# A change to a kernel

A Trainium2 kernel in raw Bass. Each change is traced through the code before it is run; then its result is given, and at the end why.

## The inputs

From the reference program:

~~~python
D_MODEL = 1024
BATCH = 1
SEQ = 512
DEPTH = 1
CHUNK = 64
Q_BLOCK = 128
N_HEADS = 8
HEAD_DIM = 64
ATTN_WIDTH = N_HEADS * 2 * HEAD_DIM
POOL_WINDOWS = (2, 4, 8, 16)
POOL_GROUP = 128
N_POOL_GROUPS = len(POOL_WINDOWS)
POOL_WIDTH = N_POOL_GROUPS * POOL_GROUP
IN_WIDTH = 3 * ATTN_WIDTH + POOL_WIDTH
N_BRANCHES = 2
N_BUCKETS = 32
MAX_DISTANCE = 128
MEM_LEN = 256
X_HEADS = 4
X_HEAD_DIM = D_MODEL // X_HEADS
N_EXPERTS = 32
TOP_K = 4
D_FF = D_MODEL
SWIGLU_ALPHA = 1.702
SWIGLU_LIMIT = 7.0
MOE_BLOCK = 128
EPS = 1e-6
kernel_name = "hybrid_diffattn_pool_moe_chunk_causal"
_drawn_inputs = setup_inputs
def setup_inputs(seed: int = 0) -> dict:
    key = jax.random.key(seed)
    ks = iter(jax.random.split(key, 40))
    L = DEPTH
    f32 = jnp.float32
    def nrm(shape, scale):
        return jax.random.normal(next(ks), shape, f32) * scale
    def gain(shape):
        return 1.0 + nrm(shape, 0.05)
    return {
        "x": nrm((BATCH, SEQ, D_MODEL), 1.0),
        "mem": nrm((BATCH, MEM_LEN, D_MODEL), 1.0),
        "norm_mix_g": gain((L, D_MODEL)),
        "w_in": nrm((L, D_MODEL, IN_WIDTH), D_MODEL ** -0.5),
        "lambda_q1": nrm((L, HEAD_DIM), 0.1),
        "lambda_k1": nrm((L, HEAD_DIM), 0.1),
        "lambda_q2": nrm((L, HEAD_DIM), 0.1),
        "lambda_k2": nrm((L, HEAD_DIM), 0.1),
        "rel_bias": nrm((N_BUCKETS, N_HEADS), 0.5),
        "subln_g": gain((L, 2 * HEAD_DIM)),
        "w_attn_up": nrm((L, ATTN_WIDTH, D_MODEL), ATTN_WIDTH ** -0.5),
        "pool_mix": nrm((L, N_POOL_GROUPS, POOL_GROUP, POOL_GROUP), POOL_GROUP ** -0.5),
        "pool_scale": 1.0 + nrm((L, POOL_WIDTH), 0.1),
        "w_pool_up": nrm((L, POOL_WIDTH, D_MODEL), POOL_WIDTH ** -0.5),
        "w_gate": nrm((L, D_MODEL, N_BRANCHES * D_MODEL), D_MODEL ** -0.5),
        "b_gate": nrm((L, N_BRANCHES * D_MODEL), 0.1),
        "w_out": nrm((L, D_MODEL, D_MODEL), D_MODEL ** -0.5),
        "norm_x_g": gain((L, D_MODEL)),
        "norm_mem_g": gain((L, D_MODEL)),
        "w_xq": nrm((L, D_MODEL, D_MODEL), D_MODEL ** -0.5),
        "w_xkv": nrm((L, D_MODEL, 2 * D_MODEL), D_MODEL ** -0.5),
        "w_xo": nrm((L, D_MODEL, D_MODEL), D_MODEL ** -0.5),
        "norm_ffn_g": gain((L, D_MODEL)),
        "w_router": nrm((L, D_MODEL, N_EXPERTS), D_MODEL ** -0.5),
        "b_router": nrm((L, N_EXPERTS), 0.01),
        "w_gu": nrm((L, N_EXPERTS, D_MODEL, 2 * D_FF), D_MODEL ** -0.5),
        "b_gu": nrm((L, N_EXPERTS, 2 * D_FF), 0.01),
        "w_down": nrm((L, N_EXPERTS, D_FF, D_MODEL), D_FF ** -0.5),
        "b_down": nrm((L, N_EXPERTS, D_MODEL), 0.01),
        "final_norm_g": gain((D_MODEL,)),
    }
def setup_inputs(seed=0):
    import zlib
    import numpy as np
    out = dict(_drawn_inputs(seed))
    spreads = {}
    factors = {'norm_x_g': 4.396, 'b_gu': 8.0, 'b_down': 8.0}
    for name, (base, spread) in spreads.items():
        noise = np.random.default_rng([zlib.crc32(name.encode()), seed]).standard_normal(out[name].shape)
        drawn = base * np.exp(spread * noise) if base else spread * noise
        out[name] = __import__('jax').numpy.asarray(drawn.astype(out[name].dtype))
    for name, factor in factors.items():
        out[name] = (out[name] * factor).astype(out[name].dtype)
    return out
~~~

## The kernel

This version passes the check below. Parts that the changes do not touch are left out, as marked.

~~~python
import math
from contextlib import ExitStack
import concourse.bass as bass
from concourse import mybir
from concourse.alu_op_type import AluOpType as ALU
F32 = mybir.dt.float32
F32R = mybir.dt.float32r
BF16 = mybir.dt.bfloat16
I32 = mybir.dt.int32
U32 = mybir.dt.uint32
ACT = mybir.ActivationFunctionType
AX = mybir.AxisListType
P = 128
D = 1024
KT = D // P
T = 512
TT = T // P
HEADS = 8
HD = 64
WINDOWS = (2, 4, 8, 16)
PAD = 16
CHUNK = 64
MEM = 256
# ... lines 24 to 26 left out
CAP = 96
EXTRA = T * TOPK // CAP
BLOCKS = E + EXTRA + 1
EPS = 1e-6
LAM_INIT = 0.8 - 0.6 * math.exp(0.0)
RELW = 640
NEG = -1e30
LIMIT = 7.0
ALPHA = 1.702
RING = 4
RAWS = 6
FIRST = 3
QTS = (0, 3, 1, 2)
# ... lines 40 to 48 stand in the diff
class Chunk:
    def __init__(self, name, c, index, first_unit, units, emptier, order):
        self.name, self.c, self.index = name, c, index
        self.first_unit, self.units = first_unit, units
        self.end_unit = first_unit + units
        self.emptier = emptier
# ... lines 55 to 61 stand in the diff
            chunks.append(Chunk(name, c, len(chunks), unit, units, emptier, emptied[emptier]))
            unit += units
            emptied[emptier] += 1
    return chunks, unit
# ... lines 66 to 71 stand in the diff
    n = abs(rel)
    large = min(8 + sum(n * n >= 64 * 2 ** j for j in range(1, 9)), 15)
    return (16 if rel > 0 else 0) + (n if n < 8 else large)
# ... lines 75 to 84 left out
def vec_column(name):
    at = 0
    for n, rows in VEC_ROWS:
        if n == name:
            return at
        at += rows
    raise KeyError(name)
def build(nc, A, out):
    with ExitStack() as ctx:
        def at(name, kb, shape, dt=F32):
            return nc.alloc_sbuf_tensor_at(name, shape, dt, offset=SB0 + int(kb * KB))
        small_at = [204 * KB]
        def small(name, shape, dt=F32):
            size = 4 if dt != BF16 else 2
            for n in shape[1:]:
                size *= n
            here = small_at[0]
            small_at[0] += (size + 31) // 32 * 32
            assert SB0 + small_at[0] <= 229344, name
            return nc.alloc_sbuf_tensor_at(name, shape, dt, offset=SB0 + here)
        def sem(name):
            return ctx.enter_context(nc.semaphore(name))
# ... lines 107 to 109 left out
        whi = at("whi", 32, [P, RING, UW], F32R)
        wlo = at("wlo", 64, [P, RING, UW], F32R)
        hThi = at("hThi", 96, [P, KT, T], F32R)
        hTlo = at("hTlo", 112, [P, KT, T], F32R)
# ... lines 114 to 121 left out
        hfT = at("hfT", 112, [P, KT, T])
        x_raw = at("x_raw", 128, [P, TT, D])
# ... lines 124 to 130 stand in the diff
        X = at("X", 160, [P, TT, D])
        kxT = at("kxT", 128, [P, KT, MEM])
# ... lines 133 to 137 left out
        relbias = at("relbias", 184, [P, 2, T])
        zexp = at("zexp", 188, [P, 2, 2, T])
        wts = at("wts", 196, [P, 2, T])
        wtsT = at("wtsT", 200, [P, 2, 4, P])
# ... lines 142 to 172 left out
        ident = small("ident", [P, P])
        ones = small("ones", [P, P], BF16)
        lower = small("lower", [P, P], BF16)
        vecT = small("vecT", [P, 53])
# ... lines 177 to 186 stand in the diff
        def later(name, shape, dt=F32):
            size = 4 if dt != BF16 else 2
# ... lines 189 to 238 left out
        relrow = at("relrow", 147, [P, E, HEADS])
        first16 = at("first16", 198.5, [P, 4, PAD])
        poolw = at("poolw", 200, [P, 4, P])
        ps = ctx.enter_context(nc.psum_tensor("ps", [P, 8, 512], F32))
# ... lines 243 to 247 left out
        hi_done, lo_done, unit_used = sem("hi_done"), sem("lo_done"), sem("unit_used")
        act_emptied, dve_emptied = sem("act_emptied"), sem("dve_emptied")
        x_in = [sem(f"x_in{t}") for t in range(TT)]
        vecs_in, lam_in, rel_in, first_in, poolw_in, mem_in, x_again, wr_in = (
            sem(n) for n in ("vecs_in", "lam_in", "rel_in", "first_in", "poolw_in", "mem_in", "x_again", "wr_in"))
        gains_in, braw_in = sem("gains_in"), sem("braw_in")
        const_step, const_ready = sem("const_step"), sem("const_ready")
        chain = sem("chain")
        vec_ps, vec_ready = sem("vec_ps"), sem("vec_ready")
        sq_done, norm_ready, turned, turn_hi, turn_lo = (
            sem(n) for n in ("sq_done", "norm_ready", "turned", "turn_hi", "turn_lo"))
        lam_dots, lam_exp = sem("lam_dots"), sem("lam_exp")
        biasrep_ready, biasrep_out = sem("biasrep_ready"), sem("biasrep_out")
        bias_in, bias_masked = sem("bias_in"), sem("bias_masked")
        pool_ready, pool_ps, mix_ready, mix_hi, mix_lo = (
            sem(n) for n in ("pool_ready", "pool_ps", "mix_ready", "mix_hi", "mix_lo"))
# ... lines 264 to 270 stand in the diff
        bias3_ready, hf_ready, hf_stored, hfT_ps, hfT_ready = (
            sem(n) for n in ("bias3_ready", "hf_ready", "hf_stored", "hfT_ps", "hfT_ready"))
        rl_ps, top_sub, top_exp, chosen_ready, rank_ps, count_ps, dest_ready, ctl_ready = (
            sem(n) for n in ("rl_ps", "top_sub", "top_exp", "chosen_ready", "rank_ps", "count_ps", "dest_ready",
                             "ctl_ready"))
        table_zeroed, table_filled, table_in = sem("table_zeroed"), sem("table_filled"), sem("table_in")
        late_const = sem("late_const")
        out_first, xo_first = sem("out_first"), sem("xo_first")
        rlT_ps, rlT_ready = sem("rlT_ps"), sem("rlT_ready")
        first_sel_ready, first_ps, first_ready = sem("first_sel_ready"), sem("first_ps"), sem("first_ready")
        zeros_ready = sem("zeros_ready")
# ... lines 282 to 286 left out
        glu_ready, gu_read, sig_ready, t_ready, hid_ready, a_turned, a_hi, a_ready = (
            sem(n) for n in ("glu_ready", "gu_read", "sig_ready", "t_ready", "hid_ready", "a_turned",
                             "a_hi", "a_ready"))
        rows_zeroed, ycur_ready, gate_ready = sem("rows_zeroed"), sem("ycur_ready"), sem("gate_ready")
        y_copied, y_added, moe_done = sem("y_copied"), sem("y_added"), sem("moe_done")
        part_in = [sem(f"part_in{t}") for t in range(TT)]
        fin_sq, fin_ready, out_stored = sem("fin_sq"), sem("fin_ready"), sem("out_stored")
# ... lines 294 to 296 left out
        W = {"q": (A["w_in"][0], 0), "k": (A["w_in"][0], D), "v": (A["w_in"][0], 2 * D), "u": (A["w_in"][0], 3 * D),
             "g0": (A["w_gate"][0], 0), "ya": (A["w_attn_up"][0], 0), "g1": (A["w_gate"][0], D),
             "yb": (A["w_pool_up"][0], 0), "xk": (A["w_xkv"][0], 0), "xv": (A["w_xkv"][0], D),
# ... lines 300 to 306 stand in the diff
            dense_loads = DENSE_UNITS // RING if m % RAWS < RING else 0
            return 16 * (dense_loads + m // RAWS + 1)
        @block.sync
        def _(sp):
# ... lines 311 to 313 left out
            def dense_unit(u):
                ch, half = UNITS[u]
                w, col = W[ch.name]
# ... lines 317 to 319 left out
                dst = raw[:, u % RING, :].rearrange("p (k n) -> p k n", k=4)
# ... lines 321 to 365 left out
        def _(pool):
# ... lines 367 to 369 left out
            pool.wait_ge(const_step, 2)
# ... lines 371 to 374 left out
            pool.dma_start(relrow[:, :, :].rearrange("p b h -> p (b h)"), A["rel_bias"].rearrange(
                "(a b) h -> a (b h)", a=1).broadcast_to([P, E * HEADS])).then_inc(rel_in, 16)
            for n, name in enumerate(("lambda_q1", "lambda_k1", "lambda_q2", "lambda_k2")):
                pool.dma_start(lamrow[:, n, :], A[name][0:1, :].broadcast_to([P, HD])).then_inc(lam_in, 16)
            pool.dma_start(first16[:, :, :].rearrange("p g t -> p (g t)"), A["first_means"].broadcast_to([P, 4 * PAD])
                           ).then_inc(first_in, 16)
# ... lines 381 to 386 stand in the diff
            pool.wait_ge(biasrep_ready, len(BUCKET_RUNS))
# ... lines 388 to 400 stand in the diff
            pool.wait_ge(mix_hi, 4)
            for t in range(MEM // P):
                pool.dma_start(mem_raw[:, t, :], A["mem"][0, t * P:(t + 1) * P, :]).then_inc(mem_in, 16)
            pool.wait_ge(unit_used, OF["xv"][-1].end_unit)
# ... lines 405 to 410 left out
            pool.dma_start(gain_ffn[:, :], A["norm_ffn_g"][0:1, :].broadcast_to([P, D])).then_inc(gains_in, 16)
# ... lines 412 to 427 left out
                   allow_small_or_imprecise_dtypes=True).then_inc(late_const, 1)
            g.iota(iota_s[:, :], [[1, CAP]], base=0, channel_multiplier=0,
# ... lines 430 to 439 stand in the diff
            def gather(block_column, copied, turned_before):
                pool.wait_ge(table_in, 16)
# ... lines 442 to 445 left out
                pool.wait_ge(idx_copied, copied)
                g.indirect_dma_start(out=xg[:, :], out_offset=None, in_=hf_rows,
# ... lines 448 to 454 stand in the diff
            def add_rows(block_column, ready, before=None):
                if before is not None:
# ... lines 457 to 463 left out
                g.indirect_dma_start(out=moe_rows, out_offset=bass.IndirectOffsetOnAxis(ap=ycur[:, 0:1], axis=0),
                                     in_=ybuf[:, :], in_offset=None, compute_op=ALU.add).then_inc(y_added, 16)
# ... lines 466 to 523 left out
        def _(act):
            s = nc.scalar
            prepared = [0]
            def prep(u):
                act.wait_ge(raw_landed[u % RING], landed(u))
                if u >= RING:
                    act.wait_ge(unit_used, u - RING + 1)
                s.activation(whi[:, u % RING, :], raw[:, u % RING, :], ACT.Copy).then_inc(hi_done, 1)
            def prep_to(end):
                while prepared[0] < min(end, DENSE_UNITS + RING):
                    prep(prepared[0])
                    prepared[0] += 1
# ... lines 536 to 545 left out
            def read_chunk(ch, tile, last=4, extra=None, held_back=0):
                act.wait_ge(unit_used, ch.end_unit)
                if extra:
                    act.wait_ge(*extra)
                for i in range(last):
                    ins = tile(i, ps[:, ch.bank + i, :])
                ins.then_inc(act_emptied, 1)
                prep_to(ch.end_unit + RING - held_back)
# ... lines 554 to 557 left out
            for t in range(TT):
# ... lines 559 to 561 left out
                s.activation(junk0[:, :], x_raw[:, t, :], ACT.Square, accum_out=stat[:, NORM_X, t:t + 1]
                             ).then_inc(sq_done, 1)
            prep_to(2)
            act.wait_ge(vec_ready, 1)
            turn_evac(0, OF["u"][0].bank, hThi, vec_column("norm_mix_g"))
# ... lines 567 to 587 stand in the diff
                    kb = QTS[st % TT] + 1
# ... lines 589 to 607 stand in the diff
            act.dma_start(moe_rows[T:, :], zeros[0:CAP, :]).then_inc(rows_zeroed, 16)
# ... lines 609 to 619 stand in the diff
            act.wait_ge(mem_in, 16 * (MEM // P))
            act.wait_ge(rows_zeroed, 16 * (TT + 2))
            squares(NORM_MEM, range(MEM // P), lambda t: mem_raw[:, t, :], junk_mem[:, :])
            def gate1_evac(ch):
                read_chunk(ch, lambda i, b: s.activation(
                    gate1[:, 4 * ch.c + i, :], b, ACT.Sigmoid,
                    bias=vecT[:, bg + 8 + 4 * ch.c + i:bg + 8 + 4 * ch.c + i + 1]))
            gate1_evac(OF["g1"][0])
            mg = vec_column("norm_mem_g")
            for k in range(KT):
                act.wait_ge(turned, KT + k // 2 * 2 + 2)
                s.activation(mThi[:, k, :], ps[:, OF["mt"][0].bank + k // 2, k % 2 * MEM:(k % 2 + 1) * MEM], ACT.Copy,
                             scale=vecT[:, mg + k:mg + k + 1]).then_inc(turn_hi, 1)
# ... lines 633 to 755 left out
        def _(dve):
# ... lines 757 to 759 left out
            def link(ins):
                links[0] += 1
                ins.then_inc(chain, 1)
                dve.wait_ge(chain, links[0])
            def prep_to(end):
                while prepared[0] < min(end, DENSE_UNITS + RING):
                    u = prepared[0]
                    dve.wait_ge(hi_done, u + 1)
                    v_.tensor_tensor(wlo[:, u % RING, :], raw[:, u % RING, :], whi[:, u % RING, :].bitcast(F32),
                                     ALU.subtract).then_inc(lo_done, 1)
                    prepared[0] += 1
            def rstd(sums, width):
                n = sums.shape[-1]
                y, t = newton[:, 0, 0:n], newton[:, 1, 0:n]
                link(v_.tensor_scalar(sums, sums, 1.0 / width, EPS, ALU.mult, ALU.add))
                link(v_.tensor_scalar(y.bitcast(I32), sums.bitcast(I32), -0.5, float(0x5F3759DF), ALU.mult, ALU.add))
                for step in range(3):
                    link(v_.scalar_tensor_tensor(out=t, in0=y, scalar=-0.5, in1=y, op0=ALU.mult, op1=ALU.mult))
                    link(v_.tensor_tensor(t, t, sums, ALU.mult))
                    link(v_.scalar_tensor_tensor(out=sums if step == 2 else y, in0=t, scalar=1.5, in1=y, op0=ALU.add,
                                                 op1=ALU.mult))
            def norm(which, tiles, dst, src):
                dve.wait_ge(sq_done, SQ_BEFORE[which] + tiles[-1] + 1)
                rstd(stat[:, which, tiles[0]:tiles[-1] + 1], D)
                for t in tiles:
                    v_.tensor_scalar(dst(t), src(t), stat[:, which, t:t + 1], None, ALU.mult).then_inc(norm_ready, 1)
            def turn_evac(turn, base, hi, lo, gcol, ks=range(KT)):
                for k in ks:
                    dve.wait_ge(turn_hi, KT * turn + k + 1)
                    v_.scalar_tensor_tensor(out=lo[:, k, :], in0=ps[:, (base + k) % 8, :], scalar=vecT[:, gcol + k:gcol + k + 1],
                                            in1=hi[:, k, :].bitcast(F32), op0=ALU.mult, op1=ALU.subtract
                                            ).then_inc(turn_lo, 1)
# ... lines 792 to 798 stand in the diff
            prep_to(2)
            turn_evac(0, OF["u"][0].bank, hThi, hTlo, vec_column("norm_mix_g"), range(KT // 2, KT))
# ... lines 801 to 815 left out
            for g, w in enumerate(WINDOWS):
# ... lines 817 to 831 left out
                link(v_.scalar_tensor_tensor(out=mixT[:, g, :], in0=padded[cur][:, PAD:], scalar=1.0 / w,
                                             in1=padded[0][:, PAD:], op0=ALU.mult, op1=ALU.subtract))
                link(v_.tensor_tensor(tmp[:, PAD:2 * PAD], padded[cur][:, PAD:2 * PAD], first16[:, g, :], ALU.mult))
# ... lines 835 to 841 stand in the diff
                v_.tensor_scalar(mixT[:, g, :], ps[:, OF["pm"][0].bank + g, :], vecT[:, pcol + g:pcol + g + 1], None,
# ... lines 843 to 894 stand in the diff
                    ins = v_.tensor_tensor(c, ps[:, ch.bank + i, :], c, ALU.mult)
                ins.then_inc(dve_emptied, 1)
                prep_to(ch.end_unit + RING)
            dve.wait_ge(dve_emptied, OF["ya"][-1].emptied)
# ... lines 899 to 1125 left out
            for t in range(0, TT, 2):
                dve.wait_ge(sq_done, 3 * TT + 2 + t + 2)
                rstd(stat[:, NORM_OUT, t:t + 2], D)
                for tt in (t, t + 1):
                    v_.scalar_tensor_tensor(out=fin[:, tt, :], in0=X[:, tt, :],
                                            scalar=stat[:, NORM_OUT, tt:tt + 1], in1=gain_out[:, :],
                                            op0=ALU.mult, op1=ALU.mult).then_inc(fin_ready, 1)
        @block.tensor
        def _(pe):
            t_ = nc.tensor
            def split_product(dst, first, second, start, stop):
                t_.matmul(dst, first[0], second[0], start=start, stop=False)
# ... lines 1138 to 1144 stand in the diff
                free_banks(ch)
                kts = 4 * ch.units
                for half in range(ch.units):
                    u = ch.first_unit + half
                    if ready:
                        pe.wait_ge(ready[0], ready[1][half])
                    pe.wait_ge(lo_done, u + 1)
                    for kk in range(4):
                        k = 4 * half + kk
                        for i in range(tiles):
                            if feature_major:
                                col = kk * 512 + i * P
                                first = (whi[:, u % RING, col:col + P], wlo[:, u % RING, col:col + P])
                                second = (act_hi[:, k, 0:n], act_lo[:, k, 0:n])
                                dst = ps[:, ch.bank + i, 0:n]
                            else:
                                first = (act_hi[:, k, i * P:(i + 1) * P], act_lo[:, k, i * P:(i + 1) * P])
                                second = (whi[:, u % RING, kk * 512:kk * 512 + 512],
                                          wlo[:, u % RING, kk * 512:kk * 512 + 512])
                                dst = ps[:, ch.bank + i, :]
                            mm = split_product(dst, first, second, k == 0, k == kts - 1)
                    mm.then_inc(unit_used, 1)
            def dense_by_tokens(chunks, act_hi, act_lo, first_done):
                for half, ch in enumerate(chunks):
                    free_banks(ch)
                    for c in range(2):
                        for j in range(2):
# ... lines 1172 to 1174 left out
                            for kk in range(4):
                                k = 4 * j + kk
                                for i in range(2):
                                    tok_ = slice((2 * half + i) * P, (2 * half + i + 1) * P)
                                    mm = split_product(
# ... lines 1180 to 1186 left out
            def turn(base, src, ready, before, done, second=None):
                for pair in range(2):
                    for k0 in (0, KT // 2):
                        if pair == 0 and k0 and second is not None:
                            pe.wait_ge(*second)
                        for t in (2 * pair, 2 * pair + 1):
                            pe.wait_ge(ready, before + t + 1)
                            for k in range(k0, k0 + KT // 2):
                                tr = t_.transpose(ps[:, (base + k) % 8, t * P:(t + 1) * P],
                                                  src[t][:, k * P:(k + 1) * P], ident[:, :])
                                if t == TT - 1:
                                    tr.then_inc(done, 1)
            pe.wait_ge(const_ready, 2)
            pe.wait_ge(vecs_in, 16 * len(VEC_ROWS))
            t_.transpose(ps[:, 6, 0:53], vecs[:, :], ident[0:53, 0:53]).then_inc(vec_ps, 1)
            pe.wait_ge(vec_ready, 1)
            turn(OF["u"][0].bank, [x_raw[:, t, :] for t in range(TT)], norm_ready, 0, turned)
# ... lines 1204 to 1265 stand in the diff
            for t in range(MEM // P):
                pe.wait_ge(norm_ready, TT + t + 1)
                for k in range(KT):
                    tr = t_.transpose(ps[:, mt.bank + k // 2, k % 2 * MEM + t * P:k % 2 * MEM + (t + 1) * P],
                                      mem_raw[:, t, k * P:(k + 1) * P], ident[:, :])
                    if t == MEM // P - 1:
                        tr.then_inc(turned, 1)
# ... lines 1273 to 1287 left out
            def cross_logits(st):
                h, qt = st // TT, st % TT
# ... lines 1290 to 1325 left out
            ROUTER, TURNED = OF["xo"][0].bank, OF["xo"][0].bank + 1
# ... lines 1327 to 1443 left out
~~~

## The check

Each version is built for the chip and then run in the instruction-level simulator with its race detector on. The run must end, and the outputs must be finite and agree with the reference within bounds. A version can fail by a data race, a semaphore race, a deadlock, NaN or inf, wrong values, a read of memory that it has not written, or a refusal by the build. The simulator fills memory that was never written with NaN and refuses most reads of bytes that still belong to an earlier tile.

## Change 1, to the kernel above

~~~diff
--- before.py
+++ after.py
@@ -40,9 +40,10 @@
 UW = 2048
 KB = 1024
 SB0 = 16512
-GROUPS = [("u", 1, 2, "dve"), ("q", 2, 2, "act"), ("k", 2, 2, "act"), ("v", 2, 2, "act"),
+GROUPS = [("u", 1, 2, "dve"), ("q", 1, 2, "act"), ("k", 1, 2, "act"), ("v", 1, 2, "act"),
           ("pm", 1, 0, "dve"),
-          ("g0", 2, 2, "act"), ("ya", 2, 2, "dve"), ("g1", 1, 2, "act"), ("mt", 1, 0, "dve"),
+          ("q", 1, 2, "fill"), ("k", 1, 2, "fill"), ("v", 1, 2, "fill"),
+          ("g0", 2, 2, "fill"), ("ya", 2, 2, "dve"), ("g1", 1, 2, "act"), ("mt", 1, 0, "dve"),
           ("g1", 1, 2, "act"), ("yb", 2, 1, "dve"),
           ("xk", 2, 2, "act"), ("xv", 2, 2, "act"), ("out", 2, 2, "dve"), ("xq", 2, 2, "act"),
           ("xo", 2, 2, "dve")]
@@ -55,7 +56,7 @@
         self.emptied = order + 1
         self.bank = 4 * (index % 2)
 def plan_chunks():
-    chunks, unit, emptied = [], 0, {"act": 0, "dve": 0}
+    chunks, unit, emptied = [], 0, {"act": 0, "dve": 0, "fill": 0}
     for name, n, units, emptier in GROUPS:
         for _ in range(n):
             c = sum(ch.name == name for ch in chunks)
@@ -66,6 +67,17 @@
 CHUNKS, DENSE_UNITS = plan_chunks()
 assert DENSE_UNITS % RING == 0
 OF = {name: [c for c in CHUNKS if c.name == name] for name, *_ in GROUPS}
+FILL = OF["q"][1:] + OF["k"][1:] + OF["v"][1:] + OF["g0"]
+TILE_MMS = 3 * KT
+CHUNK_MMS = 4 * TILE_MMS
+STEPS = HEADS * TT
+def filled(it):
+    if it >= STEPS + 2:
+        return CHUNK_MMS * len(FILL)
+    return min(17 * max(min(it + 1, 17), 0) + 9 * max(it - 16, 0), CHUNK_MMS * len(FILL))
+def unit_filled(u):
+    n = u - FILL[0].first_unit
+    return CHUNK_MMS * (n // 2) + (3 * TILE_MMS + TILE_MMS // 2 if n % 2 == 0 else CHUNK_MMS)
 VEC_ROWS = (("norm_mix_g", 8), ("norm_x_g", 8), ("norm_mem_g", 8), ("norm_ffn_g", 8), ("b_gate", 16),
             ("pool_scale", 4), ("subln_g", 1))
 def bucket(rel):
@@ -124,7 +136,7 @@
         qa = at("qa", 128, [P, HEADS, T])
         branch = at("branch", 128, [P, KT, T])
         kT = at("kT", 144, [P, HEADS, T])
-        v = at("v", 160, [P, TT, D])
+        v = at("v", 160, [P, HEADS, TT, P])
         aThi = at("aThi", 144, [P, HEADS, T], F32R)
         aTlo = at("aTlo", 160, [P, HEADS, T], F32R)
         gate1 = at("gate1", 144, [P, KT, T])
@@ -177,10 +189,13 @@
         wr = small("wr", [P, KT, E])
         stat = small("stat", [P, 5, 4])
         lam4 = small("lam4", [P, 8])
-        att = small("att", [P, 2, 8])
+        att = small("att", [P, 8, 8])
         asq = small("asq", [P, P])
         ssa = small("ssa", [P, HEADS * TT])
-        newton = small("newton", [P, 2, HEADS * TT])
+        newton = small("newton", [P, 2, 4])
+        aeps = small("aeps", [P, HEADS * TT])
+        ascale = small("ascale", [P, HEADS * TT])
+        mhalf = small("mhalf", [P, 1])
         gsub = lam4[:, 5:6]
         xst = small("xst", [P, 4, 4])
         late = [196 * KB]
@@ -264,7 +279,11 @@
         logits_ps, z_ready, neg_ready, exp_ready, w_ready, wT_ps, wT_ready, av_ps, av_read, asq_ready = (
             sem(n) for n in ("logits_ps", "z_ready", "neg_ready", "exp_ready", "w_ready", "wT_ps", "wT_ready",
                              "av_ps", "av_read", "asq_ready"))
-        a_normed, aT_ps, aT_hi, aT_lo = (sem(n) for n in ("a_normed", "aT_ps", "aT_hi", "aT_lo"))
+        asum_ready = sem("asum_ready")
+        aeps_ready, ascale_ready, aT_ps, aT_hi, aT_lo = (
+            sem(n) for n in ("aeps_ready", "ascale_ready", "aT_ps", "aT_hi", "aT_lo"))
+        tile_filled, tile_emptied, gate0_ready = sem("tile_filled"), sem("tile_emptied"), sem("gate0_ready")
+        rel_negated = sem("rel_negated")
         merged_f, merged_h, merged_l = sem("merged_f"), sem("merged_h"), sem("merged_l")
         xl_ps, xneg, xexp, xp_ready, xpT_ps, xpT_ready, xo_ps, xo_hi, xo_lo = (
             sem(n) for n in ("xl_ps", "xneg", "xexp", "xp_ready", "xpT_ps", "xpT_ready", "xo_ps", "xo_hi", "xo_lo"))
@@ -300,7 +319,6 @@
              "out": (A["w_out"][0], 0), "xq": (A["w_xq"][0], 0), "xo": (A["w_xo"][0], 0)}
         UNITS = [(ch, h) for ch in CHUNKS for h in range(ch.units)]
         MAIN, TAIL = DENSE_UNITS - 4, DENSE_UNITS
-        STEPS = HEADS * TT
         def landed(u):
             return 16 * (u // RING + 1)
         def moe_landed(m):
@@ -381,6 +399,8 @@
             pool.dma_start(poolw[:, :, :], A["pool_mix"][0].rearrange("g c d -> c g d")).then_inc(poolw_in, 16)
             pool.dma_start(wr[:, :, :], A["w_router"][0].rearrange("(k p) e -> p k e", p=P)).then_inc(wr_in, 16)
             pool.wait_ge(rel_in, 16)
+            g.tensor_scalar(relrow[:, :, :], relrow[:, :, :], -1.0, None, ALU.mult).then_inc(rel_negated, 1)
+            pool.wait_ge(rel_negated, 1)
             for b, c0, c1 in BUCKET_RUNS:
                 g.tensor_copy(biasrep[:, :, c0:c1], relrow[:, b, :].unsqueeze(2).broadcast_to([P, HEADS, c1 - c0])
                               ).then_inc(biasrep_ready, 1)
@@ -388,13 +408,35 @@
             pool.dma_start(bias_rows.rearrange("h p c -> p h c"), biasrep[:, :, :]).then_inc(biasrep_out, 16)
             pool.wait_ge(biasrep_out, 16)
             pool.wait_ge(sq_done, TT)
-            for h in range(HEADS):
-                if h >= 2:
-                    pool.wait_ge(z_ready, 2 * TT * (h - 1))
+            def load_bias(h):
                 src = bass.AP(tensor=bias_rows.tensor, offset=h * P * RELW + P - 1, ap=[[RELW - 1, P], [1, T]])
                 pool.dma_start(relbias[:, h % 2, :], src).then_inc(bias_in, 16)
+            def mask_bias(h):
                 pool.wait_ge(bias_in, 16 * (h + 1))
-                g.memset(relbias[0:CHUNK, h % 2, T - CHUNK:T], NEG).then_inc(bias_masked, 1)
+                g.memset(relbias[0:CHUNK, h % 2, T - CHUNK:T], -NEG).then_inc(bias_masked, 1)
+            g.memset(mhalf[:, :], -0.5).then_inc(const_step, 1)
+            pool.wait_ge(const_step, 3)
+            load_bias(0)
+            mask_bias(0)
+            load_bias(1)
+            mask_bias(1)
+            for st in range(STEPS):
+                pool.wait_ge(exp_ready, 2 * st + 2)
+                g.tensor_scalar(aeps[:, st:st + 1], att[:, st % 8, 4:5], att[:, st % 8, 4:5], 2 * HD * EPS, ALU.mult,
+                                ALU.mult).then_inc(aeps_ready, 1)
+                pool.wait_ge(aeps_ready, st + 1)
+                pool.wait_ge(asq_ready, st + 1)
+                g.tensor_tensor(aeps[:, st:st + 1], aeps[:, st:st + 1], ssa[:, st:st + 1], ALU.add
+                                ).then_inc(asum_ready, 1)
+                pool.wait_ge(asum_ready, st + 1)
+                g.tensor_tensor(ascale[:, st:st + 1], aeps[:, st:st + 1], mhalf[:, :], ALU.pow
+                                ).then_inc(ascale_ready, 1)
+                h = (st + 3) // TT + 1
+                if st % TT == 1 and h < HEADS:
+                    pool.wait_ge(z_ready, 2 * TT * (h - 1))
+                    load_bias(h)
+                if st % TT == 3 and h < HEADS:
+                    mask_bias(h)
             pool.wait_ge(av_ps, STEPS)
             g.memset(zeros[:, :], 0.0).then_inc(zeros_ready, 1)
             pool.wait_ge(mix_lo, 4)
@@ -430,10 +472,10 @@
                    allow_small_or_imprecise_dtypes=True).then_inc(late_const, 1)
             g.memset(pick[:, :], 1.0).then_inc(const_step, 1)
             for n in range(3):
-                pool.wait_ge(const_step, 4 + n)
+                pool.wait_ge(const_step, 5 + n)
                 g.affine_select(out=pick[E * n:E * n + E, :], in_=pick[E * n:E * n + E, :], compare_op=ALU.is_equal,
                                 fill=0.0, base=0, pattern=[[-1, E]], channel_multiplier=1).then_inc(const_step, 1)
-            pool.wait_ge(const_step, 7)
+            pool.wait_ge(const_step, 8)
             pool.wait_ge(late_const, 7)
             pool.dma_start(slot_table.rearrange("(s b) a -> s (b a)", b=BLOCKS), empty[:, :, :].rearrange("s b a -> s (b a)")
                            ).then_inc(table_zeroed, 16)
@@ -448,7 +490,7 @@
                                      in_offset=bass.IndirectOffsetOnAxis(ap=idx_cur[:, :], axis=0)
                                      ).then_inc(gathered, 16)
             def select(sel, e, ready, biased=None, used=None):
-                pool.wait_ge(const_step, 7)
+                pool.wait_ge(const_step, 8)
                 if used is not None:
                     pool.wait_ge(biased, used)
                 g.tensor_copy(sel[:, 0:CAP], pick[:, bass.ds(e, 1)].broadcast_to([3 * E, CAP])).then_inc(ready, 1)
@@ -567,21 +609,38 @@
             act.wait_ge(lam_dots, 1)
             s.activation(lam4[:, 2:4], lam4[:, 0:2], ACT.Exp).then_inc(lam_exp, 1)
             prep_to(OF["u"][0].end_unit + RING)
-            for ch in OF["q"]:
-                read_chunk(ch, lambda i, b: s.activation(qa[:, 4 * ch.c + i, :], b, ACT.Copy, scale=HD ** -0.5))
+            read_chunk(OF["q"][0], lambda i, b: s.activation(qa[:, i, :], b, ACT.Copy, scale=-HD ** -0.5))
             act.wait_ge(biasrep_out, 16)
-            for ch in OF["k"]:
-                read_chunk(ch, lambda i, b: s.activation(kT[:, 4 * ch.c + i, :], b, ACT.Copy))
-            for ch in OF["v"]:
-                read_chunk(ch, lambda i, b: s.activation(v[:, i, ch.c * 512:ch.c * 512 + 512], b, ACT.Copy),
-                           held_back=2 * ch.c)
+            read_chunk(OF["k"][0], lambda i, b: s.activation(kT[:, i, :], b, ACT.Copy))
+            read_chunk(OF["v"][0], lambda i, b: s.activation(
+                v[:, 0:4, i, :], b.rearrange("p (h d) -> p h d", h=4), ACT.Copy))
+            def read_tile(n):
+                if n % 4 == 3:
+                    act.wait_ge(unit_used, FILL[n // 4].end_unit)
+                else:
+                    act.wait_ge(tile_filled, 3 * (n // 4) + n % 4 + 1)
+                i, b = n % 4, ps[:, 6 + n % 2, :]
+                if n < 4:
+                    s.activation(qa[:, 4 + i, :], b, ACT.Copy, scale=-HD ** -0.5).then_inc(tile_emptied, 1)
+                elif n < 8:
+                    s.activation(kT[:, 4 + i, :], b, ACT.Copy).then_inc(tile_emptied, 1)
+                elif n < 12:
+                    s.activation(v[:, 4:8, i, :], b.rearrange("p (h d) -> p h d", h=4), ACT.Copy
+                                 ).then_inc(tile_emptied, 1)
+                else:
+                    act.wait_ge(aT_ps, n - 12 + 1)
+                    s.activation(branch[:, n - 12, :], b, ACT.Copy).then_inc(tile_emptied, 1)
+            def turn_head(h):
+                act.wait_ge(aT_ps, h + 1)
+                s.activation(aThi[:, h, :], ps[:, 5, :], ACT.Copy, scale=gsub).then_inc(aT_hi, 1)
+            read = 0
             for it in range(STEPS + 4):
                 if it < STEPS:
                     n = P * (QTS[it % TT] + 1)
-                    act.wait_ge(neg_ready, it + 1)
+                    act.wait_ge(z_ready, 2 * it + 2)
                     for m in range(2):
-                        s.activation(zexp[:, it % 2, m, 0:n], zexp[:, it % 2, m, 0:n], ACT.Exp,
-                                     bias=att[:, it % 2, 2 + m:3 + m], accum_out=att[:, it % 2, 4 + m:5 + m]
+                        s.activation(zexp[:, it % 2, m, 0:n], zexp[:, it % 2, m, 0:n], ACT.Exp, scale=-1.0,
+                                     bias=att[:, it % 8, m:m + 1], accum_out=att[:, it % 8, 4 + m:5 + m]
                                      ).then_inc(exp_ready, 1)
                 st = it - 1
                 if 0 <= st < STEPS:
@@ -589,19 +648,29 @@
                     act.wait_ge(wT_ps, st + 1)
                     if st >= 2:
                         act.wait_ge(av_ps, st - 1)
-                    s.activation(wtsT[:, st % 2, 0:kb, :], ps[:, 4 + st % 2, 0:kb * P].rearrange(
+                    s.activation(wtsT[:, st % 2, 0:kb, :], ps[:, 2, 0:kb * P].rearrange(
                         "p (k q) -> p k q", k=kb), ACT.Copy).then_inc(wT_ready, 1)
-                st = it - 4
+                st = it - 3
                 if 0 <= st < STEPS:
-                    h, qt = st // TT, QTS[st % TT]
-                    act.wait_ge(av_read, st + 1)
+                    act.wait_ge(av_ps, st + 1)
                     if st > 0:
                         act.wait_ge(asq_ready, st)
-                    s.activation(asq[:, :], qa[:, h, qt * P:(qt + 1) * P], ACT.Square,
-                                 accum_out=ssa[:, TT * h + qt:TT * h + qt + 1]).then_inc(asq_ready, 1)
-            for h in range(HEADS):
-                act.wait_ge(aT_ps, h + 1)
-                s.activation(aThi[:, h, :], ps[:, (OF["g0"][0].bank + h) % 8, :], ACT.Copy, scale=gsub).then_inc(aT_hi, 1)
+                    s.activation(asq[:, :], ps[:, 3 + st % 2, 0:P], ACT.Square, accum_out=ssa[:, st:st + 1]
+                                 ).then_inc(asq_ready, 1)
+                if it % TT == 0 and it >= 2 * TT:
+                    turn_head(it // TT - 2)
+                while read < 4 * len(FILL) and filled(it - 1) >= TILE_MMS * (read + 1):
+                    read_tile(read)
+                    read += 1
+                while prepared[0] < FILL[-1].end_unit + RING and filled(it - 2) >= unit_filled(prepared[0] - RING):
+                    prep(prepared[0])
+                    prepared[0] += 1
+            turn_head(HEADS - 1)
+            bg = vec_column("b_gate")
+            for k in range(KT):
+                act.wait_ge(tile_emptied, 12 + k + 1)
+                s.activation(branch[:, k, :], branch[:, k, :], ACT.Sigmoid, bias=vecT[:, bg + k:bg + k + 1]
+                             ).then_inc(gate0_ready, 1)
             act.wait_ge(zeros_ready, 1)
             for t in range(TT):
                 act.dma_start(moe_rows[t * P:(t + 1) * P, :], zeros[:, :]).then_inc(rows_zeroed, 16)
@@ -609,11 +678,7 @@
             act.dma_start(hf_rows[T:, :], zeros[0:CAP, :]).then_inc(rows_zeroed, 16)
             for i in range(4):
                 s.activation(mixhi[:, i, :], mixT[:, i, :], ACT.Copy).then_inc(mix_hi, 1)
-            prep_to(OF["v"][-1].end_unit + RING)
-            bg = vec_column("b_gate")
-            for ch in OF["g0"]:
-                read_chunk(ch, lambda i, b: s.activation(
-                    branch[:, 4 * ch.c + i, :], b, ACT.Sigmoid, bias=vecT[:, bg + 4 * ch.c + i:bg + 4 * ch.c + i + 1]))
+            prep_to(FILL[-1].end_unit + RING)
             for ch in OF["ya"]:
                 act.wait_ge(dve_emptied, ch.emptied)
                 prep_to(ch.end_unit + RING)
@@ -792,7 +857,8 @@
             dve.wait_ge(vec_ps, 1)
             link(v_.tensor_copy(vecT[:, :], ps[:, 6, 0:53]))
             sub = vec_column("subln_g")
-            v_.tensor_scalar(gsub, vecT[:, sub:sub + 1], 1.0 - LAM_INIT, None, ALU.mult).then_inc(vec_ready, 1)
+            v_.tensor_scalar(gsub, vecT[:, sub:sub + 1], (1.0 - LAM_INIT) * math.sqrt(2 * HD), None, ALU.mult
+                             ).then_inc(vec_ready, 1)
             norm(NORM_X, range(TT), lambda t: x_raw[:, t, :], lambda t: x_raw[:, t, :])
             prep_to(1)
             turn_evac(0, OF["u"][0].bank, hThi, hTlo, vec_column("norm_mix_g"), range(KT // 2))
@@ -835,7 +901,7 @@
                 v_.tensor_tensor(mixT[:, g, 0:PAD], tmp[:, PAD:2 * PAD], padded[0][:, PAD:2 * PAD],
                                  ALU.subtract).then_inc(pool_ready, 1)
                 dve.wait_ge(pool_ready, g + 1)
-            prep_to(OF["v"][-1].end_unit + RING - 2)
+            prep_to(OF["v"][0].end_unit + RING - 2)
             pcol = vec_column("pool_scale")
             for g in range(4):
                 dve.wait_ge(pool_ps, g + 1)
@@ -843,52 +909,52 @@
                                  ALU.mult).then_inc(mix_ready, 1)
             dve.wait_ge(mix_ready, 4)
             v_.memset(newton[:, 0, 0:1], 0.0).then_inc(dve_emptied, 1)
-            for it in range(STEPS + 3):
+            prep_to(OF["v"][0].end_unit + RING)
+            def turn_head(h):
+                dve.wait_ge(aT_hi, h + 1)
+                v_.scalar_tensor_tensor(out=aTlo[:, h, :], in0=ps[:, 5, :], scalar=gsub,
+                                        in1=aThi[:, h, :].bitcast(F32), op0=ALU.mult, op1=ALU.subtract
+                                        ).then_inc(aT_lo, 1)
+            for it in range(STEPS + 4):
                 if it < STEPS:
-                    h, qt, b = it // TT, QTS[it % TT], it % 2
-                    n = P * (qt + 1)
+                    h, b, n = it // TT, it % 2, P * (QTS[it % TT] + 1)
+                    if it >= 2:
+                        dve.wait_ge(w_ready, it - 1)
                     dve.wait_ge(logits_ps, it + 1)
                     dve.wait_ge(bias_masked, h + 1)
                     for m in range(2):
-                        v_.tensor_tensor_reduce(zexp[:, b, m, 0:n], ps[:, 2 * b + m, 0:n], relbias[:, h % 2, T - n:T],
-                                                1.0, -3e38, ALU.add, ALU.max, att[:, b, m:m + 1]).then_inc(z_ready, 1)
-                    dve.wait_ge(z_ready, 2 * it + 2)
-                    v_.tensor_scalar(att[:, b, 2:4], att[:, b, 0:2], -1.0, None, ALU.mult).then_inc(neg_ready, 1)
+                        v_.tensor_tensor_reduce(zexp[:, b, m, 0:n], ps[:, m, 0:n], relbias[:, h % 2, T - n:T],
+                                                1.0, 3e38, ALU.add, ALU.min, att[:, it % 8, m:m + 1]
+                                                ).then_inc(z_ready, 1)
+                st = it - 4
+                if 0 <= st < STEPS:
+                    h, qt = st // TT, QTS[st % TT]
+                    dve.wait_ge(ascale_ready, st + 1)
+                    v_.tensor_scalar(qa[:, h, qt * P:(qt + 1) * P], ps[:, 3 + st % 2, 0:P], ascale[:, st:st + 1], None,
+                                     ALU.mult).then_inc(av_read, 1)
                 st = it - 1
                 if 0 <= st < STEPS:
-                    b, n = st % 2, P * (QTS[st % TT] + 1)
+                    b, n, a = st % 2, P * (QTS[st % TT] + 1), st % 8
                     dve.wait_ge(exp_ready, 2 * st + 2)
-                    link(v_.reciprocal(att[:, b, 6:8], att[:, b, 4:6]))
-                    link(v_.tensor_scalar(zexp[:, b, 1, 0:n], zexp[:, b, 1, 0:n], att[:, b, 7:8], lam4[:, 4:5],
+                    link(v_.reciprocal(att[:, a, 6:7], att[:, a, 5:6]))
+                    link(v_.tensor_scalar(att[:, a, 7:8], att[:, a, 6:7], att[:, a, 4:5], lam4[:, 4:5],
                                           ALU.mult, ALU.mult))
                     if st >= 2:
                         dve.wait_ge(wT_ps, st - 1)
-                    v_.scalar_tensor_tensor(out=wts[:, b, 0:n], in0=zexp[:, b, 0, 0:n], scalar=att[:, b, 6:7],
-                                            in1=zexp[:, b, 1, 0:n], op0=ALU.mult, op1=ALU.add).then_inc(w_ready, 1)
-                    dve.wait_ge(w_ready, st + 1)
-                st = it - 3
-                if 0 <= st < STEPS:
-                    h, qt = st // TT, QTS[st % TT]
-                    dve.wait_ge(av_ps, st + 1)
-                    v_.tensor_copy(qa[:, h, qt * P:(qt + 1) * P], ps[:, 6 + st % 2, 0:P]).then_inc(av_read, 1)
-            dve.wait_ge(asq_ready, STEPS)
-            rstd(ssa[:, :], 2 * HD)
-            for h in range(HEADS):
-                o = qa[:, h, :].rearrange("p (q d) -> p q d", q=TT)
-                v_.tensor_tensor(o, o, ssa[:, h * TT:(h + 1) * TT].unsqueeze(2).broadcast_to([P, TT, P]),
-                                 ALU.mult).then_inc(a_normed, 1)
-            for h in range(HEADS):
-                dve.wait_ge(aT_hi, h + 1)
-                v_.scalar_tensor_tensor(out=aTlo[:, h, :], in0=ps[:, (OF["g0"][0].bank + h) % 8, :], scalar=gsub,
-                                        in1=aThi[:, h, :].bitcast(F32), op0=ALU.mult, op1=ALU.subtract
-                                        ).then_inc(aT_lo, 1)
+                    v_.scalar_tensor_tensor(out=wts[:, b, 0:n], in0=zexp[:, b, 1, 0:n], scalar=att[:, a, 7:8],
+                                            in1=zexp[:, b, 0, 0:n], op0=ALU.mult, op1=ALU.add).then_inc(w_ready, 1)
+                if it % TT == 1 and it > 2 * TT:
+                    turn_head(it // TT - 2)
+                while prepared[0] < FILL[-1].end_unit + RING and filled(it - 3) >= unit_filled(prepared[0] - RING):
+                    prep_to(prepared[0] + 1)
+            turn_head(HEADS - 1)
             for i in range(4):
                 dve.wait_ge(mix_hi, i + 1)
                 v_.tensor_tensor(mixlo[:, i, :], mixT[:, i, :], mixhi[:, i, :].bitcast(F32),
                                  ALU.subtract).then_inc(mix_lo, 1)
-            prep_to(OF["g0"][-1].end_unit + RING)
+            prep_to(FILL[-1].end_unit + RING)
             for ch in OF["ya"]:
-                dve.wait_ge(act_emptied, OF["g0"][ch.c].emptied)
+                dve.wait_ge(gate0_ready, 4 * ch.c + 4)
                 dve.wait_ge(unit_used, ch.end_unit)
                 for i in range(4):
                     c = branch[:, 4 * ch.c + i, :]
@@ -1138,7 +1204,10 @@
                 t_.matmul(dst, first[0], second[1], start=False, stop=False)
                 return t_.matmul(dst, first[1], second[0], start=False, stop=stop)
             def free_banks(ch):
-                if ch.index >= 2:
+                if ch.name == "ya":
+                    pe.wait_ge(av_read, STEPS)
+                    pe.wait_ge(tile_emptied, 4 * len(FILL))
+                elif ch.index >= 2:
                     old = CHUNKS[ch.index - 2]
                     pe.wait_ge(act_emptied if old.emptier == "act" else dve_emptied, old.emptied)
             def dense(ch, act_hi, act_lo, feature_major, ready=None, n=T, tiles=4):
@@ -1204,62 +1273,108 @@
             halves = (KT // 2, KT)
             dense(OF["u"][0], hThi, hTlo, True, (turn_lo, halves))
             dense(OF["q"][0], hThi, hTlo, True)
-            dense(OF["q"][1], hThi, hTlo, True)
-            for ch in OF["k"]:
-                dense(ch, hThi, hTlo, True)
-            for ch in OF["v"]:
-                dense(ch, hThi, hTlo, False)
+            dense(OF["k"][0], hThi, hTlo, True)
+            dense(OF["v"][0], hThi, hTlo, False)
             pe.wait_ge(poolw_in, 16)
             pe.wait_ge(pool_ready, 4)
             free_banks(OF["pm"][0])
             for g in range(4):
                 t_.matmul(ps[:, OF["pm"][0].bank + g, :], poolw[:, g, :], mixT[:, g, :], start=True, stop=True
                           ).then_inc(pool_ps, 1)
-            pe.wait_ge(act_emptied, OF["v"][-1].emptied)
+            pe.wait_ge(act_emptied, OF["v"][0].emptied)
+            pe.wait_ge(dve_emptied, OF["pm"][0].emptied)
+            def fill():
+                for c, ch in enumerate(FILL):
+                    for i in range(4):
+                        n = 4 * c + i
+                        if n >= 2:
+                            pe.wait_ge(tile_emptied, n - 1)
+                        for half in range(2):
+                            u = ch.first_unit + half
+                            if i == 0:
+                                pe.wait_ge(lo_done, u + 1)
+                            for kk in range(4):
+                                k = 4 * half + kk
+                                if ch.name != "v":
+                                    col = kk * 512 + i * P
+                                    first = (whi[:, u % RING, col:col + P], wlo[:, u % RING, col:col + P])
+                                    second = (hThi[:, k, :], hTlo[:, k, :])
+                                else:
+                                    first = (hThi[:, k, i * P:(i + 1) * P], hTlo[:, k, i * P:(i + 1) * P])
+                                    second = (whi[:, u % RING, kk * 512:kk * 512 + 512],
+                                              wlo[:, u % RING, kk * 512:kk * 512 + 512])
+                                dst = ps[:, 6 + n % 2, :]
+                                t_.matmul(dst, first[0], second[0], start=k == 0, stop=False)
+                                yield
+                                t_.matmul(dst, first[0], second[1], start=False, stop=False)
+                                yield
+                                mm = t_.matmul(dst, first[1], second[0], start=False, stop=k == KT - 1)
+                                if kk == 3 and i == 3:
+                                    mm.then_inc(unit_used, 1)
+                                elif k == KT - 1:
+                                    mm.then_inc(tile_filled, 1)
+                                yield
+            filler = fill()
+            issued = [0]
+            def fill_to(count):
+                while issued[0] < count:
+                    next(filler)
+                    issued[0] += 1
             def logits(st):
                 h, qt = st // TT, QTS[st % TT]
                 n = P * (qt + 1)
-                if st >= 2:
-                    pe.wait_ge(z_ready, 2 * (st - 1))
+                if st >= 1:
+                    pe.wait_ge(z_ready, 2 * st)
+                if st == HEADS // 2 * TT:
+                    pe.wait_ge(tile_emptied, 8)
                 for m in range(2):
-                    mm = t_.matmul(ps[:, 2 * (st % 2) + m, 0:n], qa[m * HD:(m + 1) * HD, h, qt * P:(qt + 1) * P],
+                    mm = t_.matmul(ps[:, m, 0:n], qa[m * HD:(m + 1) * HD, h, qt * P:(qt + 1) * P],
                                    kT[m * HD:(m + 1) * HD, h, 0:n], start=True, stop=True)
                 mm.then_inc(logits_ps, 1)
             logits(0)
+            def turn_head(h):
+                pe.wait_ge(av_read, TT * (h + 1))
+                if h >= 1:
+                    pe.wait_ge(aT_lo, h)
+                for q in range(TT):
+                    tr = t_.transpose(ps[:, 5, q * P:(q + 1) * P], qa[:, h, q * P:(q + 1) * P], ident[:, :])
+                tr.then_inc(aT_ps, 1)
             for it in range(STEPS + 2):
+                third = (filled(it) - filled(it - 1)) // 3
+                if it % TT == 0 and it >= 2 * TT:
+                    turn_head(it // TT - 2)
                 if it + 1 < STEPS:
                     logits(it + 1)
+                fill_to(filled(it - 1) + third)
                 st = it - 1
                 if 0 <= st < STEPS:
                     pe.wait_ge(w_ready, st + 1)
-                    if st >= 2:
-                        pe.wait_ge(wT_ready, st - 1)
+                    if st >= 1:
+                        pe.wait_ge(wT_ready, st)
                     for kb in range(QTS[st % TT] + 1):
-                        tr = t_.transpose(ps[:, 4 + st % 2, kb * P:(kb + 1) * P], wts[:, st % 2, kb * P:(kb + 1) * P],
+                        tr = t_.transpose(ps[:, 2, kb * P:(kb + 1) * P], wts[:, st % 2, kb * P:(kb + 1) * P],
                                           ident[:, :])
                     tr.then_inc(wT_ps, 1)
+                fill_to(filled(it - 1) + 2 * third)
                 st = it - 2
                 if 0 <= st < STEPS:
                     h = st // TT
                     pe.wait_ge(wT_ready, st + 1)
                     if st >= 2:
                         pe.wait_ge(av_read, st - 1)
+                    if st == HEADS // 2 * TT:
+                        pe.wait_ge(tile_emptied, 12)
                     qt = QTS[st % TT]
                     for kb in range(qt + 1):
-                        mm = t_.matmul(ps[:, 6 + st % 2, 0:P], wtsT[:, st % 2, kb, :], v[:, kb, h * P:(h + 1) * P],
+                        mm = t_.matmul(ps[:, 3 + st % 2, 0:P], wtsT[:, st % 2, kb, :], v[:, h, kb, :],
                                        start=kb == 0, stop=kb == qt)
                     mm.then_inc(av_ps, 1)
-            pe.wait_ge(av_read, STEPS)
-            for h in range(HEADS):
-                pe.wait_ge(a_normed, h + 1)
-                for q in range(TT):
-                    tr = t_.transpose(ps[:, (OF["g0"][0].bank + h) % 8, q * P:(q + 1) * P], qa[:, h, q * P:(q + 1) * P], ident[:, :])
-                tr.then_inc(aT_ps, 1)
-            for ch in OF["g0"]:
-                pe.wait_ge(aT_lo, 4 * (ch.c + 1))
-                dense(ch, hThi, hTlo, True)
+                if it < STEPS:
+                    fill_to(filled(it))
+            fill_to(filled(STEPS + 2))
+            turn_head(HEADS - 1)
             for ch in OF["ya"]:
-                dense(ch, aThi, aTlo, True)
+                dense(ch, aThi, aTlo, True, (aT_lo, (4, 8)))
             dense(OF["g1"][0], hThi, hTlo, True)
             mt = OF["mt"][0]
             free_banks(mt)
~~~

### Trace

1. Diff inventory.
- GROUPS/plan: q, k, v are split; their second halves and g0 become "fill" chunks. `filled`, `unit_filled` are new.
- SBUF: `v` becomes [P,HEADS,TT,P]; `att` gets 8 slots; `newton` shrinks; `aeps`, `ascale`, `mhalf` are added. Seven semaphores are added, `a_normed` goes.
- Pool: negated bias, `mhalf`, a per-step scale loop, bias loads inside it, const_step waits raised by one.
- ACT: negated q, `read_tile`, `turn_head`, Square straight from PSUM, late gate sigmoid.
- DVE: min instead of max, scaled copy into `qa`, one weight formula, interleaved `turn_head`.
- PE: `free_banks` for ya, `fill()`, logits in banks 0-1, wT in 2, av in 3-4, turn in 5, fill in 6-7.

2. Plan. Units: u 0-1, q 2-3, k 4-5, v 6-7, q 8-9, k 10-11, v 12-13, g0 14-17, ya 18-21. Indices: pm 4 (bank 0), and, as before, ya 10 and 11, g1 12. act_emptied is q1, k2, v3, then g1 4; dve_emptied is u1, pm2, ya 3 and 4. The increments printed give those counts.

3. Space. The small area has 229344-16512-208896 = 3936 bytes. Printed tensors: 512+256+256+224+1024+96+32+256+512+128+32+128+128+32+64 = 3680. That leaves 256 bytes; whether left-out lines hold more small tensors is not shown. Growth is 256 bytes.

4. Arithmetic. z = -(qk/8) - bias, masked +1e30; the exp is `scale=-1.0` with bias min(z), so exp(min-z) is at most 1 and masked entries give 0. Weights are e0 + e1*(s0/s1)*lam, the old weights times s0. The norm is a'/sqrt(sum/128 + EPS*s0^2), which equals sqrt(128)*a'*(sum+128*EPS*s0^2)^-0.5. `aeps` holds s0*s0*128*EPS and `gsub` holds sqrt(2*HD). The algebra agrees.

5. Can an `att` slot be overwritten while Pool reads it? ACT step `it` writes slot it%8, last read by Pool for it-8. DVE iteration it-1 waited for ascale of it-5 before z(it), and ACT waits z_ready 2*it+2. Ordered.

6. zexp: z(it) waits `w_ready, it - 1`, so step it-2 is consumed. wts waits wT_ps of st-2; wtsT waits av_ps of st-2. Square rewrites `asq` only after asq_ready st. All close.

7. PSUM. Banks 0-1: logits(st) waits z_ready 2*st. Bank 2: wT waits wT_ready st. Banks 3-4: av(st) waits av_read st-1, and DVE reads after ascale, which follows ACT's Square of that bank, so the two readers never meet. Bank 5: the next head waits aT_lo h; DVE waits aT_hi. Banks 6-7: tile n waits tile_emptied n-1, the same-parity tile. No collision.

8. Aliases. aThi (144) lies on kT and aTlo (160) on v, each 2 KiB per head. aThi head h follows aT_ps h+1, past the logits and av matmuls of head h; the Trainium skill says matmuls start and complete in program order. With the new v layout, head h occupies exactly the bytes of aTlo head h. branch (128) lies on qa; `act.wait_ge(aT_ps, n - 12 + 1)` protects head n-12.

9. First use of late halves. logits(16) is issued at PE it=15 with tile_emptied 8; tile 7 ends at 192 and ACT reads it at it=12 (filled(11)=204). av(16) at it=18 waits tile_emptied 12; tile 11 ends at 288 and filled(16)=289, so ACT reads at it=17.

10. Can fill deadlock PE against ACT? Tile n starts at product 24n and needs tile n-2, which ACT reads at j, the first with filled(j-1) >= 24(n-1). In the 17 phase filled(j-1) <= 24n-8, and the first third adds 5, so PE cannot stall on it before the transposes of iteration j, which ACT iteration j needs. The second third may stall, but by then wT_ps of step j-1 and av_ps of step j-3 exist. In the 9 phase the margin is larger.

11. Weight units. ACT and DVE have 12 prepared before attention. Unit 12 needs unit 8 used at 84; filled(4)=85, so ACT at it=6 and DVE at it=7; PE needs it past 192, at it=11. Units 16-17 are prepared at ACT it=18 and needed past 384, at it=27.

12. End of the loop. filled(33)=442, filled(34)=480. ACT reads tile 17 at it=33 and tiles 18-19 at it=35. Tile 19 waits aT_ps 8. PE reaches `turn_head(7)` after fill 480, needing only tile 17 emptied, av_read 32 (ascale from ACT's Square at it=34) and aT_lo 7 (DVE it=33). No cycle. tile_filled counts three per chunk, and the fourth tile uses unit_used.

13. Bias. Pool st=1 loads head 2 after z_ready 8, and st=21 loads head 7 after z_ready 48, head 5 finished. At st=21 Pool needs z(23), which needs ascale of 18 only. The mask at st=23 precedes z(28). Each load is followed by its own wait before the next, so bias_in has one DMA in flight.

14. Is `pool.wait_ge(const_step, 3)` the increment of `mhalf`? The old pick wait of 4 implies three earlier increments: two before the wait for 2, and a third whose place is left out. The value 3 fits it coming later; the shift to 5+n and 8 fits as well. Left-out waits on const_step elsewhere cannot be judged.

15. ya[0] takes banks 0-3 after av_read 32 and tile_emptied 20; ya[1] takes bank 5 only after ya[0] waited aT_lo 8. The gate is sigmoided under gate0_ready 4*c+4. `newton` serves rstd with at most 4 columns in the printed calls.

16. Operands: Pool touches only SBUF (`att`, `ssa`, `aeps`, `mhalf`). The Trainium skill does not say whether pow is available there in tensor_tensor. Left-out DVE lines inside the pool-window loop are another unseen risk.

17. Weighed: no printed line yields a fault. The riskiest new access is ACT writing `branch` over `qa`, closed by the aT_ps wait in read_tile. The forecast is a pass, with residual risk in left-out lines.

Verdict before the run: it passes the check (chance of passing: 77 in 100).

### Result

The version passed the check. It also gave the right result on a Trainium2 chip.

## Why change 1 passed

A near version failed with a data race:

~~~text
RaceCondition: Single-core race (core 0)
WRITE(att_124) without proper synchronization with prior op READ(att_124) which is Pool instruction #56, but this WRITE is only synchronized with Pool instructions through #55.
Prior Instruction I-618 :  PL TensorScalarPtr wait:S[exp_ready]>=2 out=[dt.float32@aeps_128_set:[[32, 128], [1, 1]]] in=[dt.float32@att_124_set+4:[[32, 128], [1, 1]], dt.float32@att_124_set+4:[[32, 128], [1, 1]], 0.000128] op0=AluOpType.mult reverse0=False op1=AluOpType.mult reverse1=False apply_transpose=False is_tensor_scalar_addr=False is_scalar_tensor_tensor=False is_tensor_tensor_scan=False negate_second_output=False  update:S[aeps_ready]++1
[cut]
~~~

From that version to this one (the hunks that bear on the fault; 3 others are left out):

~~~diff
--- before.py
+++ after.py
@@ -190,5 +190,5 @@
         stat = small("stat", [P, 5, 4])
         lam4 = small("lam4", [P, 8])
-        att = small("att", [P, 4, 8])
+        att = small("att", [P, 8, 8])
         asq = small("asq", [P, P])
         ssa = small("ssa", [P, HEADS * TT])
@@ -423,5 +423,5 @@
             for st in range(STEPS):
                 pool.wait_ge(exp_ready, 2 * st + 2)
-                g.tensor_scalar(aeps[:, st:st + 1], att[:, st % 4, 4:5], att[:, st % 4, 4:5], 2 * HD * EPS, ALU.mult,
+                g.tensor_scalar(aeps[:, st:st + 1], att[:, st % 8, 4:5], att[:, st % 8, 4:5], 2 * HD * EPS, ALU.mult,
                                 ALU.mult).then_inc(aeps_ready, 1)
                 pool.wait_ge(aeps_ready, st + 1)
@@ -436,6 +436,6 @@
                     pool.wait_ge(z_ready, 2 * TT * (h - 1))
                     load_bias(h)
-                if st % TT == 3 and h - 1 < HEADS and h - 1 >= 2:
-                    mask_bias(h - 1)
+                if st % TT == 3 and h < HEADS:
+                    mask_bias(h)
             pool.wait_ge(av_ps, STEPS)
             g.memset(zeros[:, :], 0.0).then_inc(zeros_ready, 1)
@@ -641,5 +641,5 @@
                     for m in range(2):
                         s.activation(zexp[:, it % 2, m, 0:n], zexp[:, it % 2, m, 0:n], ACT.Exp, scale=-1.0,
-                                     bias=att[:, it % 4, m:m + 1], accum_out=att[:, it % 4, 4 + m:5 + m]
+                                     bias=att[:, it % 8, m:m + 1], accum_out=att[:, it % 8, 4 + m:5 + m]
                                      ).then_inc(exp_ready, 1)
                 st = it - 1
@@ -924,5 +925,5 @@
                     for m in range(2):
                         v_.tensor_tensor_reduce(zexp[:, b, m, 0:n], ps[:, m, 0:n], relbias[:, h % 2, T - n:T],
-                                                1.0, 3e38, ALU.add, ALU.min, att[:, it % 4, m:m + 1]
+                                                1.0, 3e38, ALU.add, ALU.min, att[:, it % 8, m:m + 1]
                                                 ).then_inc(z_ready, 1)
                 st = it - 4
@@ -934,5 +935,5 @@
                 st = it - 1
                 if 0 <= st < STEPS:
-                    b, n, a = st % 2, P * (QTS[st % TT] + 1), st % 4
+                    b, n, a = st % 2, P * (QTS[st % TT] + 1), st % 8
                     dve.wait_ge(exp_ready, 2 * st + 2)
                     link(v_.reciprocal(att[:, a, 6:7], att[:, a, 5:6]))
~~~

The deciding place is reuse of `att`. Pool reads `att[:, st % 8, 4:5]` late, and ACT writes that column again through `accum_out`. The code decides it: the writer must follow a wait that covers Pool's read.

DVE's only wait on Pool's scale chain is `dve.wait_ge(ascale_ready, st + 1)` with st = it - 4, placed after z(it). So z(it) is ordered only behind ascale of step it - 5. ACT's exp inherits that through `act.wait_ge(z_ready, 2 * it + 2)`. With 8 slots, step 8 reuses slot 0 and step 3's scale is already done, so Pool's read for step 0 is past.

With 4 slots, step 4 reuses slot 0 before any ascale wait. The message names the read: I-618, waiting `S[exp_ready]>=2`, reading `att_124_set+4`, which is st = 0. The write is synchronized only through Pool #55, and the read is #56. The writer is not printed; by column it is likely ACT's `accum_out` at step 4.

The near version differed elsewhere too. If its `h` line is the one in the passing version, `mask_bias(h - 1)` would mask head 2 only at the end of Pool's step 7. That needs the Square at ACT's it = 10, while z(8) waits for the mask: a cycle, not run. The passing version masks head 2 at st = 3.

The trace in hindsight. Step 5 decided it: "DVE iteration it-1 waited for ascale of it-5 before z(it)" against a last Pool read for it-8. With 4 slots the last Pool read would be for it-4, one step newer than the it-5 that the wait covers. Step 13 closed the bias order and step 12 the end of the fill; filled(33) = 289 + 153 = 442 and filled(34) = 480 recount correctly. Step 14 inferred a left-out third `const_step` increment, steps 3 and 15 rested on printed tensors and calls only, and step 16 left pow on Pool open. The result settles these for this kernel: the build accepted the space and the pow, and both the simulator and the chip gave right values.

To carry over. When a small per-step buffer gains a reader on another engine, find the newest step that reader is proven to have finished when the slot is rewritten, and compare that distance with the slot count.
